# A change to a kernel

A Trainium2 kernel in Tile. Each change is traced through the code before it is run; then its result is given, and at the end why.

## The inputs

From the reference program:

~~~python
D_MODEL = 1024
BATCH = 1
SEQ = 256
DEPTH = 2
N_EVEN = (DEPTH + 1) // 2
N_ODD = DEPTH // 2
N_VRES = max(N_EVEN - 1, 0)
MIX_HALF = D_MODEL // 2
RW_WIDTH = MIX_HALF
RW_HEAD_DIM = 64
RW_HEADS = RW_WIDTH // RW_HEAD_DIM
RW_DECAY_RANK = 64
RW_ICLR_RANK = 64
RW_GATE_RANK = 128
RW_VRES_RANK = 32
RW_SHIFT_COLS = 3 * RW_WIDTH + RW_DECAY_RANK + RW_ICLR_RANK + RW_GATE_RANK
RW_SPLITS = (RW_WIDTH, 2 * RW_WIDTH, 3 * RW_WIDTH, 3 * RW_WIDTH + RW_DECAY_RANK,
             3 * RW_WIDTH + RW_DECAY_RANK + RW_ICLR_RANK)
RW_LN_EPS = 64e-5
POOL_WIDTH = MIX_HALF
POOL_WINDOWS = (2, 4, 8, 16)
POOL_GROUPS = len(POOL_WINDOWS)
POOL_GROUP_DIM = POOL_WIDTH // POOL_GROUPS
EVEN_IN = RW_SHIFT_COLS + POOL_WIDTH
EVEN_MIX = RW_WIDTH + POOL_WIDTH
DA_WIDTH = MIX_HALF
DA_HEAD_DIM = 64
DA_VALUE_DIM = 2 * DA_HEAD_DIM
DA_HEADS = DA_WIDTH // DA_VALUE_DIM
DA_QK_COLS = DA_HEADS * 2 * DA_HEAD_DIM
ROPE_THETA = 10000.0
Q_BLOCK = 128
SUBLN_EPS = 1e-5
S5_WIDTH = MIX_HALF
def setup_inputs(seed=0):
    out = dict(first_inputs(seed))
    for name, value in second_inputs(seed + 1).items():
        if name != "x":
            out[name + "_2"] = value
    return out
def setup_inputs(seed=0):
    import zlib
    import numpy as np
    out = dict(_drawn_inputs(seed))
    spreads = {}
    factors = {'rw_a0': 2.94,
     'rw_ln_g': 3.434,
     'rw_ln_b': 2.908,
     'da_q_norm': 4.146,
     'da_k_norm': 6.255,
     'da_lam_q1': 3.899,
     'da_lam_k1': 5.083,
     'da_subln': 4.423,
     's5_a_re': 64.0,
     's5_a_im': 24.928,
     's5_log_step': 23.016,
     's5_b_re': 25.064,
     's5_b_im': 30.112,
     's5_c_re': 25.528,
     's5_c_im': 28.512,
     'moe_b_group': 3.385,
     'moe_b_expert': 3.596,
     'conv_b_2': 3.132,
     'd_skip_2': 6.34,
     'ssd_norm_w_2': 4.168,
     'norm_ffn_w_2': 2.98,
     'final_norm_w_2': 8.259}
    for name, (base, spread) in spreads.items():
        noise = np.random.default_rng([zlib.crc32(name.encode()), seed]).standard_normal(out[name].shape)
        drawn = base * np.exp(spread * noise) if base else spread * noise
        out[name] = jnp.asarray(drawn.astype(out[name].dtype))
    for name, factor in factors.items():
        out[name] = (out[name] * factor).astype(out[name].dtype)
    return out
~~~

## The kernel

This version passes the check below. Parts that the changes do not touch are left out, as marked.

~~~python
import math
from contextlib import ExitStack
import numpy as np
import concourse.bass as bass
import concourse.tile as tile
from concourse import mybir
from concourse._compat import with_exitstack
F32 = mybir.dt.float32
F32R = mybir.dt.float32r
I32 = mybir.dt.int32
AF = mybir.ActivationFunctionType
OP = mybir.AluOpType
AX = mybir.AxisListType
T = 256
D = 1024
P = 128
NK = D // P
# ... lines 18 to 20 left out
WARM = dict(start=4, router=6, places=1)
# ... lines 22 to 24 left out
ENG = {
    "k2": "v", "t1": "v", "b00": "v", "b01": "v", "b10": "v", "b11": "v", "ar": "g", "bp": "g", "pl": "v",
# ... lines 27 to 51 left out
PSUM_BUFS = {"mm": 4, "sml": 4}
# ... lines 53 to 63 left out
class Stream:
    def __init__(self, ahead=2, then=lambda: None):
        self.items, self.loads, self.at, self.then = [], [], [], then
        self.ahead, self.done, self.loaded, self.mid = ahead, 0, 0, None
    def add(self, steps, load, mm, end):
        self.items.append((steps, load, mm, end))
        self.at += [(len(self.items) - 1, i) for i in range(steps)]
        return len(self.items)
    def step(self, n=1):
        for _ in range(2 * n - (self.mid is not None)):
            self.half()
    def half(self):
        self.products()
        self.then()
    def products(self):
        if self.mid:
            item, i = self.at[self.done]
            steps, _, _, end = self.items[item]
            for _ in self.mid:
                pass
            self.mid, self.loads[self.done] = None, None
# ... lines 85 to 90 left out
        self.mid = self.items[item][2](i, self.loads[self.done])
        next(self.mid)
    def prepare(self):
        while self.loaded < min(len(self.at), self.done + self.ahead + 1):
            if self.loaded == len(self.loads):
                item, i = self.at[self.loaded]
                self.loads.append(self.items[item][1](i))
            self.loads[self.loaded] = self.loads[self.loaded]()
            self.loaded += 1
    def fetch(self, n=None):
        for item, i in self.at[len(self.loads):n]:
            self.loads.append(self.items[item][1](i))
# ... lines 103 to 105 left out
class Model:
    def __init__(self, ctx, tc, I, out, taps=None):
        self.tc, self.nc, self.I, self.out = tc, tc.nc, I, out
# ... lines 109 to 111 left out
        self.cons = pool("cons", 1)
        self.wraw = pool("wraw", 3)
        self.wsp = pool("wsp", 3)
        self.act = pool("act", 1)
        self.sm = pool("sm", 2)
        self.ps = pool("ps", 1, space=bass.MemoryType.PSUM)
        self.n, self.halves = 0, {}
        self.dma = nc.sync.dma_start
        self.router, self.feeder, self.feeds, self.rest, self.ahead = None, None, [], None, None
# ... lines 121 to 137 left out
    def packed(self, name, parts):
        n = sum(w for _, w in parts)
        t = self.cons.tile([P, n], F32, tag="stage", name="c_" + name)
        self.dma(t, self.I["c_" + name])
# ... lines 142 to 145 left out
    def name(self, s):
        self.n += 1
        return f"{s}_{self.n}"
    def u8(self, shape, dt=F32):
        return self.act.tile(list(shape), dt, tag="u8", name=self.name("u8"), bufs=U8)
    def u4(self, shape, key, dt=F32):
        half = self.halves.pop(key, None)
        if half is None:
            t = self.u8([P, 2, 1024], dt)
            half, self.halves[key] = t[:, 0], t[:, 1]
        half = half[:, :int(np.prod(shape[1:]))]
        names = "abcd"[:len(shape) - 1]
        return half.rearrange("p (%s) -> p %s" % (" ".join(names), " ".join(names)), **dict(zip(names, shape[1:])))
    def blocks(self, n, dt=F32):
        out = []
        for b0 in range(0, n, 8):
            t = self.u8([P, min(8, n - b0), T], dt)
            out += [t[:, b, :] for b in range(t.shape[1])]
        return out
    def pairs(self, n):
        out = []
        for b0 in range(0, n, 4):
            t = self.u8([P, 2, min(4, n - b0), T], F32R)
            out += [(t[:, 0, b, :], t[:, 1, b, :]) for b in range(t.shape[2])]
        return out
    def s(self, tag, shape, dt=F32):
        n = int(np.prod(shape[1:])) * 4
        cls, bufs = SM_CLASS.get(tag) or (("s4", 5) if n > 2048 else ("s2", 6) if n > 1024 else ("s1", 9) if n > 256 else ("s0", 15))
        return self.sm.tile(list(shape), dt, tag=cls, name=self.name(tag), bufs=bufs)
    def psum(self, tag, shape=(P, 512)):
        return self.ps.tile(list(shape), F32, tag=tag, name=self.name("ps_" + tag), bufs=PSUM_BUFS[tag])
    def keep_warm(self, n, tag="sml", pin=False):
        ps = self.psum(tag)
        for i in range(n):
            ins = self.nc.tensor.matmul(ps[:, :3 * P], self.masks[:, 0], self.masks, start=True, stop=True)
            if pin and i == 0:
                self.tc.keep_in_program_order(ins)
# ... lines 183 to 185 left out
    def columns(self, name, vecs):
        nc = self.nc
        total = sum(n // P for _, _, _, n in vecs)
# ... lines 189 to 191 left out
        for _, ap, off, n in vecs:
            self.dma(rows[r:r + n // P], rows_of(ap, off, n // P))
            r += n // P
        pt = self.psum("mm")
        nc.tensor.transpose(pt[:, :total], rows[:total], self.ident[:total, :total])
        cols = self.cons.tile([P, total], F32, tag="cols_" + ("first" if name in ("even", "odd") else name), name="cols_" + name)
        nc.vector.tensor_copy(cols, pt[:, :total])
        out, r = {}, 0
        for nm, _, _, n in vecs:
            out[nm] = cols[:, r:r + n // P]
            r += n // P
        return out
    def rsqrt(self, out, src, scale, eps, shape):
        nc = self.nc
        t = self.s("rs_t", shape)
        nc.vector.tensor_scalar(t, src, scale, eps, op0=OP.mult, op1=OP.add)
        w = shape[-1]
        nc.gpsimd.tensor_tensor(out, t, self.mhalf[:, :w], op=OP.pow)
    def load_split(self, w, row0, nrow, col0, ncol, steps, first=False):
        nc, raw = self.nc, []
        def load(i):
# ... lines 213 to 217 left out
            src, after = raw[0][:, i % 2], i if first else None
            def split():
                both = self.wsp.tile([P, 2, nrow, ncol], F32R, tag="hl", name=self.name("whl"))
                hi, lo = both[:, 0], both[:, 1]
                ins = nc.scalar.activation(hi, src, AF.Copy)
                if after == 2:
                    self.tc.keep_in_program_order(ins)
                self.nsplit += 1
                eng = nc.gpsimd if after in (0, 1) or self.on_pool and self.nsplit % self.on_pool == 0 else nc.vector
# ... lines 227 to 230 left out
    def split(self, hi, lo, src):
        self.nc.scalar.activation(hi, src, AF.Copy)
        self.nc.vector.tensor_tensor(lo, src, hi.bitcast(F32), op=OP.subtract)
    def mm3(self, out, wt, xt, start, stop, x_first=False, pin=False):
# ... lines 235 to 239 left out
        for i, (a, b) in enumerate(prods):
            ins = nc.tensor.matmul(out, a, b, start=start and i == 0, stop=stop and i == 2)
            if pin and i == 0:
                self.tc.keep_in_program_order(ins)
    def item_t(self, w, col0, x, evac, ncol=512, pin=True, first=False):
        kt = 1024 // ncol
        nb, st = ncol // P, {}
        def mm(i, hl):
            if i == 0:
                st["ps"] = [self.psum("mm") for _ in range((nb + 1) // 2)]
# ... lines 250 to 262 left out
        return steps, self.load_split(w, 0, kt, col0, ncol, steps, first), mm, end
    def item_n(self, w, col0, x, evac, row0=0, nk=None, pin=True):
        st = {}
        nk = nk or w.shape[0] // P
        def mm(i, hl):
            if i == 0:
                st["ps"] = [self.psum("mm") for _ in range(2)]
# ... lines 270 to 279 left out
        return nk // KT, self.load_split(w, row0, KT, col0, 512, nk // KT), mm, lambda: None
    def squares(self, t, col0, ncol, eng=None):
# ... lines 282 to 286 left out
        if eng is None:
            nc.scalar.activation(scr, v, AF.Square, scale=1.0 / 32, accum_out=part)
# ... lines 289 to 296 left out
    def norm_t(self, gain, warm=0):
        nc = self.nc
        xT = self.pairs(NK)
        self.keep_warm(warm, "mm", pin=True)
        pts = [self.psum("sml") for _ in range(NK // 2)]
        for t in range(2):
# ... lines 303 to 305 left out
            for k in range(NK):
# ... lines 307 to 309 left out
        for k in range(NK):
            src = pts[k // 2][:, k % 2 * T:(k % 2 + 1) * T]
            hi, lo = xT[k]
            g = gain[:, k:k + 1]
            nc.scalar.activation(hi, src, AF.Copy, scale=g)
            nc.vector.scalar_tensor_tensor(lo, src, g, hi.bitcast(F32), op0=OP.mult, op1=OP.subtract)
        return xT
    def add_x(self, col0, ncol=512, last=True):
        nc = self.nc
        def evac(t, ps):
            nc.vector.tensor_tensor(self.x[:, t, col0:col0 + ncol], self.x[:, t, col0:col0 + ncol], ps, op=OP.add)
            if last and self.feeder:
                self.feeds.append([self.feeder(t, col0 // 512), 0])
            if last and (self.router or not self.feeder):
# ... lines 324 to 332 left out
    def quarters(self, feeder):
        self.feeds = [[feeder(t, half), 1] for half in range(2) for t in range(2)]
# ... lines 335 to 337 left out
    def begin(self):
        self.drain()
        if self.rest:
            self.feeds.append([self.rest, 1])
            self.rest = None
    def turner(self, cc, gain, xT):
        banks = {}
        def turn(t, half):
            if not xT:
                xT.extend(self.pairs(NK))
            if t == 0:
                banks[half] = [self.psum("sml") for _ in range(2)]
            for j in range(4):
                k, o = 4 * half + j, j % 2 * T + t * P
                self.nc.tensor.transpose(banks[half][j // 2][:, o:o + P], self.x[:, t, k * P:(k + 1) * P], self.ident)
            yield 2
            for j in range(4 * t):
                k = 4 * half + j
                src, (hi, lo), g = banks[half][j // 2][:, j % 2 * T:(j % 2 + 1) * T], xT[k], cc[gain][:, k:k + 1]
                self.nc.scalar.activation(hi, src, AF.Copy, scale=g)
                self.nc.vector.scalar_tensor_tensor(lo, src, g, hi.bitcast(F32), op0=OP.mult, op1=OP.subtract)
            for u in range(2 * t):
                self.squares(u, half * 512, 512, self.nc.vector if u and half else None)
        return turn
    def scales(self):
        rr = [self.rstd(t) for t in range(2)]
        pr = self.psum("sml")
        for t in range(2):
            self.nc.tensor.matmul(pr[:, t * P:(t + 1) * P], rr[t].to_broadcast([P, P]), self.ident, start=t == 0, stop=t == 1)
        rb = self.cons.tile([P, T], F32, tag="rb", name=self.name("rb"))
        self.nc.scalar.activation(rb, pr[:, :T], AF.Copy)
        return rr, rb
    def moe_ahead(self, l):
        nc, I = self.nc, self.I
        gcol = self.s("gcol", [P, NK])
        nc.sync.dma_start(gcol, I["norm_ffn_g"][l].rearrange("(j p) -> p j", j=NK))
        wr = self.s("wr", [P, NK, 36])
        nc.sync.dma_start(wr[:, :, 0:4], I["moe_w_group"][l].rearrange("(j p) g -> p j g", j=NK))
        nc.sync.dma_start(wr[:, :, 4:36], I["moe_w_expert"][l].rearrange("(j p) g -> p j g", j=NK))
        nc.vector.tensor_tensor(wr, wr, gcol.unsqueeze(2).to_broadcast([P, NK, 36]), op=OP.mult)
        br = self.s("br", [P, 36])
        nc.sync.dma_start(br[:, 0:4], bcast(I["moe_b_group"], l * 4, 4))
        nc.sync.dma_start(br[:, 4:36], bcast(I["moe_b_expert"], l * 32, 32))
# ... lines 381 to 387 stand in the diff
            next(weights[0])
# ... lines 389 to 403 stand in the diff
                             stop=t == 1 and half == 1 and j == 3, skip_group_check=True)
    def moe(self, l, ahead=None, middle=None, after=None):
        nc, I, tc = self.nc, self.I, self.tc
        V, G, A, E = nc.vector, nc.gpsimd, nc.scalar, nc.tensor
        if not ahead:
            ahead = self.moe_ahead(l)
# ... lines 410 to 421 stand in the diff
            V.scalar_tensor_tensor(lg[:, t], pl[:, t * 36:t * 36 + 36], rr[t], br, op0=OP.mult, op1=OP.add)
        def top(v, n):
            m = self.s("tp_m", [P, 2])
            V.tensor_reduce(m, v, axis=AX.X, op=OP.max)
            c = self.s("tp_c", [P, 2, n])
            for t in range(2):
                V.scalar_tensor_tensor(c[:, t], v[:, t], m[:, t:t + 1], self.falling[:, :n], op0=OP.is_ge, op1=OP.mult)
            mi = self.s("tp_i", [P, 2])
            V.tensor_reduce(mi, c, axis=AX.X, op=OP.max)
# ... lines 431 to 433 left out
        self.keep_warm(WARM["router"], pin=True)
# ... lines 435 to 442 left out
        V.tensor_tensor(eq, other, mine, op=OP.is_equal)
        V.tensor_tensor(cmp[:, :, :, 0:8], other, mine, op=OP.is_gt)
        V.tensor_tensor(cmp[:, :, :, 8:16], eq, self.earlier.unsqueeze(1).to_broadcast([P, 2, 8, 8]), op=OP.mult)
        rank = self.s("rank", [P, 2, 8])
        V.tensor_reduce(rank, cmp, axis=AX.X, op=OP.add)
        both = self.s("both", [P, 2, 8])
        V.tensor_scalar(both, rank, 1.5, None, op0=OP.is_lt)
        def by_expert(dst, src):
            V.tensor_tensor(dst.rearrange("p t (g e) -> p t g e", g=4), src.unsqueeze(2).to_broadcast([P, 2, 4, 8]),
# ... lines 452 to 457 stand in the diff
        E.matmul(pp[:, 32:64], self.ones, mk[:, 0, :], start=False, stop=True, skip_group_check=True)
        self.keep_warm(WARM["places"], pin=True)
        pos = self.s("pos", [P, 2, 32])
        V.scalar_tensor_tensor(pos, pp[:, :64].rearrange("p (t e) -> p t e", t=2), 1.0, mk, op0=OP.add, op1=OP.mult)
        ge = self.s("ge", [P, 2, 4])
        V.tensor_tensor(ge, lg[:, :, 0:4], gm.unsqueeze(2).to_broadcast([P, 2, 4]), op=OP.subtract)
        oh1, oh2, e2 = (self.s(n, [P, 2, 8]) for n in ("oh1", "oh2", "e2"))
        m1, m2 = self.s("m1", [P, 2]), self.s("m2", [P, 2])
        V.tensor_scalar(oh1, rank, 0.5, None, op0=OP.is_lt)
        V.tensor_tensor(oh2, both, oh1, op=OP.subtract)
        V.tensor_reduce(m1, es, axis=AX.X, op=OP.max)
        V.tensor_tensor(e2, es, oh2, op=OP.mult)
        V.tensor_reduce(m2, e2, axis=AX.X, op=OP.add)
        ex = self.s("ex", [P, 2])
        V.tensor_tensor(ex, m2, m1, op=OP.subtract)
        A.activation(ge, ge, AF.Exp)
        A.activation(ex, ex, AF.Exp)
        gate = self.s("gate", [P, 2, 32])
        def gates():
# ... lines 477 to 487 left out
            by_expert(gate, oh1)
        over = {}
        def beyond():
# ... lines 491 to 494 left out
            V.tensor_reduce(cmax, pc[:, 0:32], axis=AX.X, op=OP.max)
            cint = over["n"] = self.s("cint", [P, 1], I32)
            V.tensor_copy(cint, cmax)
            gov = over["gates"] = self.s("gov", [P, 2, 32])
            V.tensor_scalar(gov, pos, float(SLOTS + 1), None, op0=OP.is_ge)
            V.tensor_tensor(gov, gov, gate, op=OP.mult)
        def check():
            self.overflowing(l, over["n"], h, over["gates"])
# ... lines 503 to 517 stand in the diff
        tags = [t for t, m in enumerate(parts) for _ in range(m)]
        pools = ((self.act, "u8", U8), (self.wraw, "w", None), (self.wsp, "hl", None))
        while True:
            for t in tags:
                pl, tag, bufs = pools[t]
                yield lambda shape: pl.tile(list(shape), F32, tag=tag, name=self.name("wx"), **({"bufs": bufs} if bufs else {}))
    def overflowing(self, l, cint, h, gov):
        nc, tc = self.nc, self.tc
        n = nc.values_load(cint[0:1, 0:1], min_val=0, max_val=T)
        with tc.If(n > SLOTS):
            halves = [self.s("ov_x", [P, 4, T]) for _ in range(2)]
            hT = [halves[j // 4][:, j % 4] for j in range(NK)]
            for j0 in range(0, NK, 2):
                pt = self.psum("mm")
# ... lines 532 to 539 left out
    def expert_weights(self, l, g, tiles, last=False, between=None):
        nc, I = self.nc, self.I
        ee = range(GROUP * g, GROUP * g + GROUP)
        wg, wu, wd = [], [], []
        def load(shape, src):
            w = next(tiles)(shape)
            nc.sync.dma_start(w, src)
            return w
        def loads():
            for to, name in ((wg, "moe_w_gate"), (wu, "moe_w_up")):
                for i in range(2):
                    to.append([load([P, 4, 512], I[name][l, e].rearrange("(p j) f -> p j f", j=NK)[:, i * 4:(i + 1) * 4, :]) for e in ee])
                    yield
            for c in range(2):
                if last and c and between:
                    between()
                if last:
                    wd.append([load([P, 4, 512], slab(I["moe_w_down"][l, e], 0, 4, c * 512, 512)) for e in ee])
                else:
                    wd.append([load([P, 2, D], I["moe_w_down"][l, e, c * 2 * P:(c + 1) * 2 * P].rearrange("(p i) d -> p i d", i=2)) for e in ee])
                yield
        down = (lambda c, m, a: wd[c][a][:, m, :]) if last else (lambda c, m, a: wd[m // 2][a][:, m % 2, c * 512:(c + 1) * 512])
        return loads(), wg, wu, down
    def expert_group(self, g, weights, h, pos, gate, meanwhile, last):
        nc = self.nc
        loads, wg, wu, wd = weights
        for _ in () if meanwhile else loads:
            pass
        mine = slice(GROUP * g, GROUP * g + GROUP)
        rows = [slice(a * SLOTS, (a + 1) * SLOTS) for a in range(GROUP)]
        oh = self.s("oh", [P, 2, GROUP, SLOTS])
        for t in range(2):
# ... lines 572 to 578 stand in the diff
            pg = self.psum("sml")
            for j in range(j0, j0 + 4):
                o = (j - j0) * P
# ... lines 582 to 591 stand in the diff
                    nc.tensor.matmul(out[r, :], xe[:, k, r], w[k // 4][a][:, k % 4, :], start=k == 0, stop=k == NK - 1,
# ... lines 593 to 598 stand in the diff
        for t in range(2):
            nc.tensor.matmul(po[:, T:T + GROUP], oh2[:, t, :], gate[:, t, mine],
                             start=t == 0, stop=t == 1)
        ohT = self.s("ohT", [P, T], F32R)
        nc.vector.tensor_copy(ohT, po[:, :T])
        sg, sj = self.s("sg", [P, 1]), self.s("sj", [P, GROUP])
        nc.vector.scalar_tensor_tensor(sj, po[:, T:T + GROUP], 1.0, self.own, op0=OP.mult, op1=OP.mult, accum_out=sg)
        pu = self.psum("mm")
        every(pu, wu)
# ... lines 608 to 612 left out
        for m in range(4):
            nc.tensor.transpose(pt[:, m * P:(m + 1) * P], sl[:, m * P:(m + 1) * P] if last else rows_[:, m // 2, m % 2], self.ident)
        hid = self.s("hid", [P, 4, P])
        nc.scalar.activation(hid, pt.rearrange("p (m s) -> p m s", m=4), AF.Copy)
        y_hi = self.s("y_hi", [P, 1024], F32R)
        y_lo = self.s("y_lo", [P, 1024], F32R)
        def down(*cs):
            pys = [self.psum("mm") for _ in cs]
# ... lines 621 to 624 left out
            for c, py in zip(cs, pys):
                sc = slice(c * 512, (c + 1) * 512)
                nc.scalar.activation(y_hi[:, sc], py, AF.Copy, scale=sg)
                nc.vector.scalar_tensor_tensor(y_lo[:, sc], py, sg, y_hi[:, sc].bitcast(F32), op0=OP.mult, op1=OP.subtract)
        def scatter(c):
            sc = slice(c * 512, (c + 1) * 512)
            for t in range(2):
# ... lines 632 to 634 left out
                self.add_x(c * 512, last=last)(t, pz)
# ... lines 636 to 638 left out
            self.feeder = feeder
            yield -1
        if last:
            down(0)
            scatter(0)
            down(1)
            return end(self.feeder)
        down(0, 1)
        scatter(0)
# ... lines 648 to 654 stand in the diff
                nc.sync.dma_start(w, I[name][l].rearrange("e (p j) f -> e p j f", j=NK)[bass.ds(e, 1), :, j, :].rearrange("a p f -> (a p) f"))
                for m in range(4):
                    nc.tensor.matmul(pss[i][m // 2][:, (m % 2) * T:(m % 2 + 1) * T], w[:, m * P:(m + 1) * P], hT[j],
                                     start=j == 0 and m % 2 == 0, stop=j == NK - 1 and m % 2 == 1, skip_group_check=True)
        hid = self.s("ov_h", [P, 4, T])
        for b in range(2):
            g = pss[0][b].rearrange("p (a t) -> p a t", a=2)
            nc.scalar.activation(hid[:, 2 * b:2 * b + 2, :], g, AF.Silu)
            nc.vector.tensor_tensor(hid[:, 2 * b:2 * b + 2, :], hid[:, 2 * b:2 * b + 2, :],
                                    pss[1][b].rearrange("p (a t) -> p a t", a=2), op=OP.mult)
        for c in range(2):
            sc = slice(c * 512, (c + 1) * 512)
            py = [self.psum("sml") for _ in range(2)]
# ... lines 668 to 676 left out
        I = self.I
# ... lines 678 to 687 left out
    def even(self, then):
        nc, I = self.nc, self.I
        V, G, A, E = nc.vector, nc.gpsimd, nc.scalar, nc.tensor
# ... lines 691 to 710 left out
        def shifted(dst, ps, b):
            A.activation(dst, ps, AF.Copy, scale=cc["om"][:, b:b + 1])
# ... lines 713 to 729 left out
        def evac_pool(m, ps):
            if m == 0:
                pool_in.append(self.u4([P, 4, T], "y"))
            A.activation(pool_in[0][:, m, :], ps, AF.Copy)
        n_p = st.add(*self.item_t(w_in, 1792, normed, evac_pool, pin=False))
        for row0, y in ((512, lambda: pooled), (0, lambda: [tuple(v[:, b] for v in mixed) for b in range(4)])):
            for s0 in range(2):
                n_out = st.add(*self.item_n(I["even_w_out"][0], s0 * 512, y, self.add_x(s0 * 512, last=row0 == 0), row0, 4, pin=False))
# ... lines 738 to 741 left out
        gates, keys = [], []
        def gated(b):
            if b == 0:
                gates.extend(self.u4([P, 4, T], "g") for _ in range(2))
            LG, BG = gates
# ... lines 747 to 756 left out
            A.activation(g, pg[:, :T], AF.Copy)
            V.scalar_tensor_tensor(BG[:, b, :], t3, cc["ln_b"][:, b:b + 1], g, op0=OP.add, op1=OP.mult)
            A.activation(LG[:, b, :], g, AF.Copy, scale=cc["ln_g"][:, b:b + 1])
        def pooling(*gs):
            if not pooled:
                pooled.extend(self.pairs(4))
            for g in gs:
                u = pool_in[0][:, g, :]
                s = u
                for k in range(g + 1):
                    n = self.s("pl", [P, T])
                    sh = 1 << k
                    eng["pl"].tensor_tensor(n[:, sh:], s[:, sh:], s[:, :T - sh], op=OP.add)
                    A.activation(n[:, :sh], s[:, :sh], AF.Copy)
# ... lines 771 to 779 left out
                A.activation(hi, pp[:, :T], AF.Copy, scale=cc["ps"][:, g:g + 1])
                V.scalar_tensor_tensor(lo, pp[:, :T], cc["ps"][:, g:g + 1], hi.bitcast(F32), op0=OP.mult, op1=OP.subtract)
        UV, MV = [], []
        def tokens(m):
# ... lines 784 to 796 left out
            A.activation(uv[0:64, 1], p4[0:64], AF.Copy)
            UV.append(uv.rearrange("p q h b i -> p q (h b) i"))
        def alone(m):
# ... lines 800 to 805 left out
            A.activation(mv, pm.rearrange("p (h s) -> p h s", h=8), AF.Copy)
            MV.append(mv)
        left = dict(t=2, m=2, g=4, p=4)
        def do(what):
            for w in what:
                if w == "s":
                    st.step()
                elif w == "h":
                    st.half()
# ... lines 815 to 824 left out
        def rest(what):
# ... lines 826 to 830 left out
        for b in range(4):
            sq = self.s("sq", [P, T])
            A.activation(sq, kT[:, b, :], AF.Square, scale=cc["k_k"][:, b:b + 1])
# ... lines 834 to 839 left out
        for b in range(4):
            A.activation(kk[:, b, :], kT[:, b, :], AF.Copy, scale=cc["k_k"][:, b:b + 1])
        def spread(vals):
# ... lines 843 to 846 left out
            A.activation(row[0:2], pt[0:2], AF.Copy)
# ... lines 848 to 862 left out
        ep, en = (self.u4([P, 4, T], "e") for _ in range(2))
        A.activation(en, logc, AF.Exp, scale=math.exp(-0.5))
        A.activation(ep, logc, AF.Exp, scale=-math.exp(-0.5))
        pc = self.s("pc", [P, 4, 4])
        A.activation(pc, ep.rearrange("p b (c t) -> p b c t", c=4)[:, :, :, 63], AF.Copy)
        k2 = self.u4([P, 4, T], "r")
        keys.append(k2)
        for b in range(4):
            A.activation(k2[:, b, :], aT[:, b, :], AF.Identity, scale=cc["k_a"][:, b:b + 1], bias=cc["oka"][:, b:b + 1])
# ... lines 872 to 874 left out
        BK = [self.u4([P, 4, 2, 2, 64], "bk") for _ in range(2)]
        AR = [self.u4([P, 4, 2, 2, 64], "ar") for _ in range(2)]
        two = lambda v: v.rearrange("p b (q t) -> p b q t", q=2)
        for m in range(2):
# ... lines 879 to 889 left out
            A.activation(ar[:, :, :, 0], two(kkn)[:, :, :, 0], AF.Copy, scale=-1.0)
# ... lines 891 to 893 left out
        for c in range(4):
            m, q = divmod(c, 2)
            sc = self.u4([P, 2, 4, P], "sc")
            for hh in range(2):
                own = self.s("bkown", [P, 4, P])
                A.activation(own, flat(BK[m][:, :, q]), AF.Copy, scale=sel[hh])
# ... lines 900 to 906 left out
        at = self.u4([P, 2, 4, P], "v")
        for m in range(2):
# ... lines 909 to 913 left out
            A.activation(at[:, m], p.rearrange("p (b j) -> p b j", b=4), AF.Copy)
# ... lines 915 to 935 left out
        def apart(dst, src):
            for q in range(2):
                A.activation(dst[:, :, 64 * q:64 * q + 64], src, AF.Copy, scale=sel[q])
        do(PLAN["sc_end"])
        X, XT, acc = [], [], []
        for m in range(2):
# ... lines 942 to 949 left out
            acc.append(self.psum("mm"))
            E.matmul(acc[m], self.ident, all8(XT[m]), start=True, stop=True, skip_group_check=True)
        for i in range(1, 6):
# ... lines 953 to 959 left out
            for m in range(2):
# ... lines 961 to 963 left out
                A.activation(XT[m], by8(acc[m]), AF.Copy)
        do(PLAN["post"])
        rest("tmgp")
        HT = self.u4([P, 2, 4, 2, 64], "hg")
        GG = self.u4([P, 2, 8, 64], "hg")
        for m in range(2):
# ... lines 970 to 977 left out
            A.activation(HT[:, m], ph.rearrange("p (b q t) -> p b q t", b=4, q=2), AF.Copy)
            do(PLAN["gg%d" % m])
        def headnorm(m):
# ... lines 981 to 994 left out
            eng["yc"].tensor_tensor(yc, yc, gates[0][:, :, tok], op=OP.mult)
            yield
            V.tensor_tensor(yc, yc, spread(rv), op=OP.mult)
            eng["yb"].tensor_tensor(yc, yc, gates[1][:, :, tok], op=OP.add)
# ... lines 999 to 1003 left out
        mixed.extend(self.u4([P, 4, T], "mx", F32R) for _ in range(2))
        for c in range(4):
            do(PLAN["ch%d" % c])
            if c == 3:
                st.fetch()
                after = then()
# ... lines 1010 to 1047 left out
            A.activation(yT[:, :, c * 64:(c + 1) * 64], py[:, :T].rearrange("p (b t) -> p b t", b=4), AF.Copy)
# ... lines 1049 to 1057 left out
        return after
    def odd_consts(self):
        nc, I, c = self.nc, self.I, self.cons
# ... lines 1061 to 1065 left out
        self.dma(nrm[:, 0, :], bcast(I["da_q_norm"], 0, 64))
        self.dma(nrm[:, 1, :], bcast(I["da_k_norm"], 0, 64))
# ... lines 1068 to 1077 left out
        for i, nm in enumerate(("da_lam_q1", "da_lam_k1", "da_lam_q2", "da_lam_k2")):
            self.dma(lv[:, i], bcast(I[nm], 0, 64))
# ... lines 1080 to 1087 left out
        self.dma(sub, bcast(I["da_subln"], 0, P))
        nc.vector.tensor_scalar(sub, sub, 1.0 - lam_init, None, op0=OP.mult)
        return cc
    def sincos(self, out_s, out_c, x, n):
# ... lines 1092 to 1102 left out
        nc.scalar.activation(h, r, AF.Sin, scale=0.5)
# ... lines 1104 to 1106 left out
    def s5_prep(self, cc):
        nc, I = self.nc, self.I
        N = 16
        V = nc.vector
        t_ = lambda n: self.s("s5_" + n, [P, N])
        are, aim = t_("are"), cc["aim"]
        V.tensor_scalar(are, cc["are"], -1e-4, None, op0=OP.min)
# ... lines 1114 to 1116 left out
        V.tensor_tensor(E, are, dt, op=OP.mult)
        V.tensor_tensor(th, aim, dt, op=OP.mult)
# ... lines 1119 to 1121 left out
        nc.scalar.activation(em1, E, AF.Tanh, scale=0.5)
        V.tensor_scalar(den, em1, -1.0, 1.0, op0=OP.mult, op1=OP.add)
        V.reciprocal(den, den)
        V.scalar_tensor_tensor(em1, em1, 2.0, den, op0=OP.mult, op1=OP.mult)
# ... lines 1126 to 1129 left out
        V.tensor_tensor(nr, em1, cs, op=OP.mult)
        V.scalar_tensor_tensor(nr, h, -2.0, nr, op0=OP.mult, op1=OP.add)
        V.tensor_tensor(ni, rho, sn, op=OP.mult)
        yield
        m2, x1 = t_("m2"), t_("x1")
        V.tensor_tensor(m2, are, are, op=OP.mult)
        V.tensor_tensor(x1, aim, aim, op=OP.mult)
        V.tensor_tensor(m2, m2, x1, op=OP.add)
        V.reciprocal(m2, m2)
        cr, ci = t_("cr"), t_("ci")
        V.tensor_tensor(cr, nr, are, op=OP.mult)
        V.tensor_tensor(x1, ni, aim, op=OP.mult)
        V.tensor_tensor(cr, cr, x1, op=OP.add)
        V.tensor_tensor(cr, cr, m2, op=OP.mult)
        V.tensor_tensor(ci, ni, are, op=OP.mult)
        V.tensor_tensor(x1, nr, aim, op=OP.mult)
        V.tensor_tensor(ci, ci, x1, op=OP.subtract)
        V.tensor_tensor(ci, ci, m2, op=OP.mult)
        yield
        lr = t_("lr")
        V.tensor_tensor(lr, rho, cs, op=OP.mult)
        fr, fi = t_("fr"), t_("fi")
        V.tensor_tensor(fr, cr, lr, op=OP.mult)
        V.tensor_tensor(x1, ci, ni, op=OP.mult)
        V.tensor_tensor(fr, fr, x1, op=OP.subtract)
        V.tensor_tensor(fi, cr, ni, op=OP.mult)
        V.tensor_tensor(x1, ci, lr, op=OP.mult)
        V.tensor_tensor(fi, fi, x1, op=OP.add)
# ... lines 1158 to 1160 left out
        for i, nm in enumerate(("s5_c_re", "s5_c_im")):
            cl = self.s("s5_cl", [P, 4, 64])
            self.dma(cl, I[nm][0].rearrange("(b n) c p -> (n c) b p", b=4))
# ... lines 1164 to 1186 left out
        for dst, nm in ((bre, "s5_b_re"), (bim, "s5_b_im")):
            self.dma(dst, I[nm][0].rearrange("(n a) p c -> (a p) n c", a=2))
# ... lines 1189 to 1255 left out
    def odd(self, cc, xT, then):
        nc, I = self.nc, self.I
        V, G, A, E = nc.vector, nc.gpsimd, nc.scalar, nc.tensor
# ... lines 1259 to 1264 left out
        def rotate(which):
            def evac(t, ps):
# ... lines 1267 to 1269 left out
                for g in range(8):
                    A.activation(sq, p3[:, g, :], AF.Square, scale=sc[0][t], accum_out=ss[:, g:g + 1])
# ... lines 1272 to 1285 left out
        def turned():
            for which, t, a in rotated:
# ... lines 1288 to 1290 left out
                for m, d in enumerate(qkT[which]):
                    A.activation(d[:, :, t * P:(t + 1) * P], pt.rearrange("p (h t) -> p h t", h=4), AF.Copy,
                                 scale=1.0 if which else self.sel[:, m:m + 1])
# ... lines 1294 to 1296 left out
        st.add(*self.item_n(w_in, 1024, normed, lambda t, ps: A.activation(v[:, t, :], ps, AF.Copy, scale=sc[0][t])))
# ... lines 1298 to 1306 left out
        for row0, x in ((512, shl), (0, ahl)):
            for s0 in range(2):
                n_out = st.add(*self.item_n(I["odd_w_out"][0], s0 * 512, lambda x=x: x, self.add_x(s0 * 512, last=row0 == 0), row0, 4))
        yield st
        uT = self.u4([P, 4, 2, P], "uk")
        qkT = [[self.u4([P, 4, T], ("qq", "uk")[which]) for _ in range(2 - which)] for which in range(2)]
# ... lines 1313 to 1320 left out
        def do(what):
            for w in what:
                if w == "s":
                    st.step()
                elif w == "h":
                    st.half()
# ... lines 1327 to 1336 left out
        keep = self.tc.keep_in_program_order
        pos = {}
        def scores(qb, h):
# ... lines 1340 to 1349 left out
            for m in range(2):
                A.activation(sc[:, m, :], pq[:, m, :n], AF.Exp, scale=0.125, bias=mx[:, m:m + 1], accum_out=sm[:, m:m + 1])
# ... lines 1352 to 1354 left out
            for m in range(2):
                A.activation(dz[:, m], self.ident, AF.Copy, scale=sm[:, m:m + 1])
            return sc, dz
        def values(qb, h, sc, dz):
# ... lines 1359 to 1367 left out
            A.activation(aT, pt[:, :n], AF.Copy)
            return aT
        def weigh(qb, h, aT):
            if h == 0:
                pos[qb] = self.psum("mm")
            po = pos[qb]
# ... lines 1374 to 1390 left out
        def attended(qb, o):
# ... lines 1392 to 1396 left out
            cols = slice(qb * P, (qb + 1) * P)
            for h, (hi, lo) in enumerate(ahl):
                ph = pt[:, h * P:(h + 1) * P]
                A.activation(hi[:, cols], ph, AF.Copy)
                V.tensor_tensor(lo[:, cols], ph, hi[:, cols].bitcast(F32), op=OP.subtract)
# ... lines 1402 to 1421 left out
    def s5_steps(self, cc, uT, zT, zf):
        nc = self.nc
        V, G, A, E = nc.vector, nc.gpsimd, nc.scalar, nc.tensor
        keep = self.tc.keep_in_program_order
        live = {}
        def turn(*ns):
            pbs = [self.psum("sml") for _ in ns]
# ... lines 1429 to 1458 left out
        def project(bp):
            ps = self.psum("mm")
# ... lines 1461 to 1511 left out
    def row_bcast(self, out, cols):
        for t in range(2):
            self.nc.tensor.matmul(out[:, t * P:(t + 1) * P], cols[:, t:t + 1].to_broadcast([P, P]), self.ident,
                                  start=t == 0, stop=t == 1)
    def inv_rms(self, yT, n, eps):
# ... lines 1517 to 1524 left out
        for t in range(2):
            ins = nc.tensor.matmul(pq[:, t:t + 1], s1[:, t * P:(t + 1) * P], self.ones[:, :1], start=t == 0, stop=t == 1)
            if t == 0:
                self.tc.keep_in_program_order(ins)
# ... lines 1529 to 1534 left out
        nc.scalar.activation(rb, pr[:, :T], AF.Copy)
        yield rb
    def second(self, cc, xT):
        st = Stream(then=self.tick)
        todo = [(f, l, n + str(l)) for l in range(2) for f, n in ((self.hybrid, "nm"), (self.ffn, "nf"))]
        stage = self.hybrid(0, cc, st, xT, lambda: cc.update(self.second_consts()))
# ... lines 1541 to 1543 left out
        for i, (f, l, gain) in enumerate(todo):
            self.feeder = None
            if i < 3:
                f, l, gain = todo[i + 1]
                xT = []
                after = f(l, cc, st, xT)
                next(after)
                self.feeder = self.turner(cc, gain, xT)
            for _ in stage:
                pass
            stage = after
            self.tap(("hm%d", "ff%d")[i % 2] % (i // 2), self.x)
        yield
    def hybrid(self, l, cc, st, xT, consts=lambda: None):
        nc, I = self.nc, self.I
        V, G, A, E = nc.vector, nc.gpsimd, nc.scalar, nc.tensor
        keep = self.tc.keep_in_program_order
# ... lines 1561 to 1589 left out
        def values_evac(s0):
            def evac(t, ps):
                if s0 % 2 == 0:
                    v[t, s0 // 2] = self.u4([P, 1024], "v%d" % (s0 // 2))
                A.activation(v[t, s0 // 2][:, (s0 % 2) * 512:(s0 % 2 + 1) * 512], ps, AF.Copy, scale=sca[0][t])
# ... lines 1595 to 1614 left out
        def ret_evac(s0):
            def evac(m, ps):
                if s0 == 0 and m == 0:
                    o_ret.extend(self.blocks(8))
                A.activation(o_ret[s0 * 4 + m], ps, AF.Copy)
            return evac
        strict, tri = self.masks[:, 1, :], self.masks[:, 0, :]
        def conv(b, dst, key):
            def evac(m, ps):
# ... lines 1624 to 1627 left out
                A.activation(acc, ps, AF.Identity, scale=cw[3][:, b + m:b + m + 1], bias=cc["cb%d" % l][:, b + m:b + m + 1])
# ... lines 1629 to 1646 left out
        def gate(s0):
# ... lines 1648 to 1652 left out
        for s0 in range(4):
            n_gate = proj(11296 + s0 * 512, gate(s0))
# ... lines 1655 to 1705 left out
        xn += self.pairs(NK)
        for k in range(NK):
# ... lines 1708 to 1835 left out
        last = None
        for g in range(4):
            st.step()
            if last:
                finish(*last)
# ... lines 1841 to 1862 left out
            last = g, ysT, ir
        st.step()
        finish(*last)
        self.on_pool = 0
        st.through(n_out)
    def ssd_dt(self, l, cc, xT, sc):
        nc, I = self.nc, self.I
        V, A, E = nc.vector, nc.scalar, nc.tensor
        raw = self.s("dt_w", [P, NK, 32])
        nc.sync.dma_start(raw, slab(I["w_in_2"][l], 0, NK, 11264, 32))
        hi, lo = self.s("dt_h", [P, NK, 32], F32R), self.s("dt_l", [P, NK, 32], F32R)
# ... lines 1874 to 1876 left out
        for k in range(NK):
            self.mm3(pd[0:32, :T], (hi[:, k], lo[:, k]), xT[k], start=k == 0, stop=k == NK - 1, pin=k == 0)
        dT = self.s("dt_t", [P, T])
        A.activation(dT[0:32], pd[0:32, :T], AF.Copy)
# ... lines 1881 to 1889 left out
        V.tensor_tensor(e, e, z, op=OP.min)
        A.activation(e, e, AF.Exp)
        V.tensor_scalar(z, z, 0.0, None, op0=OP.max)
# ... lines 1893 to 1919 left out
    def ffn(self, l, cc, st, xT):
        nc, I = self.nc, self.I
# ... lines 1922 to 1924 left out
        def gate(s0):
# ... lines 1926 to 1941 left out
        for s0 in range(0, FB * P, 512):
            n = min(512, FB * P - s0)
            st.add(*self.item_t(w, s0, lambda: xT, gate(s0), n))
            st.add(*self.item_t(w, FB * P + s0, lambda: xT, up(s0, n), n))
        for s0 in range(2):
            last = st.add(*self.item_n(wd, s0 * 512, lambda: hid, self.add_x(s0 * 512)))
# ... lines 1948 to 1950 left out
        st.through(last)
    def second_consts(self):
        nc, I, c = self.nc, self.I, self.cons
# ... lines 1954 to 1958 left out
        nc.scalar.activation(self.strict_ones[:, 0], self.masks[:, 1], AF.Copy)
        nc.scalar.activation(self.strict_ones[:, 1], self.ones, AF.Copy)
# ... lines 1961 to 1979 left out
    def final(self, cc):
# ... lines 1981 to 1984 left out
        half = [slice(0, 512), slice(512, D)]
        y = [self.s("fy", [P, D]) for _ in range(2)]
        for t in range(2):
            nc.gpsimd.tensor_tensor(y[t][:, half[0]], self.x[:, t, half[0]], fin[:, half[0]], op=OP.mult)
        for t, r in enumerate([self.rstd(t) for t in range(2)]):
            nc.scalar.activation(y[t][:, half[0]], y[t][:, half[0]], AF.Copy, scale=r)
            nc.vector.scalar_tensor_tensor(y[t][:, half[1]], self.x[:, t, half[1]], r, fin[:, half[1]], op0=OP.mult, op1=OP.mult)
            for h in half:
                nc.sync.dma_start(o[:, t, h], y[t][:, h])
    def start(self):
# ... lines 1995 to 1997 left out
        self.keep_warm(WARM["start"], "mm")
    def shared(self):
        self.nc.sync.dma_start(self.masks, self.I["c_masks"])
        self.ones = self.const("ones", [P, P])
        t = self.const("places", [P, SLOTS + 4 + 64 + GROUP])
        self.iota, self.falling = t[:, :SLOTS], t[:, SLOTS:SLOTS + 4]
        self.earlier = t[:, SLOTS + 4:SLOTS + 68].rearrange("p (i j) -> p i j", i=8)
        self.own = t[:, SLOTS + 68:]
@with_exitstack
def tile_model(ctx, tc, I, out, stages=("even", "moe0", "odd", "moe1", "b2"), taps=None):
    m = Model(ctx, tc, I, out, taps)
# ... lines 2009 to 2019 stand in the diff
        prepared(m.second(cb, xT), m.turner(cb, "nm0", xT))
        yield
    def prepared(stage, turner):
        st = next(stage)
        after[:] = turner, lambda: st.fetch(2), stage
    def run(prep):
        if prep:
            for _ in prep:
                pass
            m.quarters(after[0])
        for _ in after[2]:
            pass
    xT, after = [], []
# ... lines 2033 to 2037 left out
    if "moe0" in stages:
        m.moe(0, m.ahead, odd_prep() if "odd" in stages else None, after)
# ... lines 2040 to 2043 left out
    xT, after = [], []
    if "moe1" in stages:
        m.moe(1, m.ahead, b2_prep() if "b2" in stages else None, after)
# ... lines 2047 to 2119 left out
~~~

## The check

Each version is built for the chip and then run in the instruction-level simulator with its race detector on. The run must end, and the outputs must be finite and agree with the reference within bounds. A version can fail by a data race, a semaphore race, a deadlock, NaN or inf, wrong values, a read of memory that it has not written, or a refusal by the build. The simulator fills memory that was never written with NaN and refuses most reads of bytes that still belong to an earlier tile. Tile gives a tile its slot at its first write; tiles of one tag take their slots in the order in which the code first writes them, while other ready work may be reordered; a deadlock over slots is found when the kernel is built.

## Change 1, to the kernel above

~~~diff
--- before.py
+++ after.py
@@ -381,7 +381,7 @@
         gain = self.s("gain", [P, D])
         nc.sync.dma_start(gain, bcast(I["norm_ffn_g"], l * D, D))
         rings = [self.ring(n, 3, 3) for n in RINGS]
-        self.router = wr, gain, self.psum("sml"), [self.s("xg", [P, NK, P]) for _ in range(2)]
+        self.router = wr, gain, self.psum("sml"), [self.s("xg", [P, NK, 64]) for _ in range(2)], self.u8([P, 2, NK, P])
         self.feeder = self.feed
         weights = self.expert_weights(l, 0, rings[0])
         for _ in range(AHEAD):
@@ -389,15 +389,15 @@
         return br, rings, weights
     def feed(self, t, half):
         nc = self.nc
-        wr, gain, pl, xg = self.router
+        wr, gain, pl, xg, _ = self.router
         cols = slice(half * 512, half * 512 + 512)
         pt = self.psum("mm")
         for j in range(4):
             nc.tensor.transpose(pt[:, j * P:(j + 1) * P], self.x[:, t, half * 512 + j * P:half * 512 + (j + 1) * P], self.ident)
         xt = self.s("xt", [P, 4, P])
         nc.scalar.activation(xt, pt.rearrange("p (j t) -> p j t", j=4), AF.Copy)
-        (nc.vector if half else nc.gpsimd).tensor_tensor(xg[t][:, :, half * 64:half * 64 + 64], self.x[:, t, cols].rearrange("q (p j) -> q j p", j=NK),
-                                gain[:, cols].rearrange("q (p j) -> q j p", j=NK), op=OP.mult)
+        if half == 0:
+            nc.gpsimd.tensor_tensor(xg[t], *(v.rearrange("q (p j) -> q j p", j=NK) for v in (self.x[:, t, cols], gain[:, cols])), op=OP.mult)
         yield 2
         for j in range(4):
             nc.tensor.matmul(pl[:, t * 36:t * 36 + 36], xt[:, j], wr[:, 4 * half + j, :], start=t == 0 and half == 0 and j == 0,
@@ -410,12 +410,14 @@
             self.quarters(self.feed)
         br, rings, weights = ahead
         self.drain()
-        _, _, pl, xg = self.router
+        _, gain, pl, xg, h = self.router
         self.router = None
         rr = [self.rstd(t) for t in range(2)]
-        h = self.u8([P, 2, NK, P])
         for t in range(2):
-            tc.keep_in_program_order(A.activation(h[:, t], xg[t], AF.Copy, scale=rr[t]))
+            tc.keep_in_program_order(A.activation(h[:, t, :, 0:64], xg[t], AF.Copy, scale=rr[t]))
+        def second_half(t):
+            tc.keep_in_program_order(V.scalar_tensor_tensor(h[:, t, :, 64:128], self.x[:, t, 512:].rearrange("q (p j) -> q j p", j=NK), rr[t],
+                                                            gain[:, 512:].rearrange("q (p j) -> q j p", j=NK), op0=OP.mult, op1=OP.mult))
         next(weights[0])
         lg = self.s("lg", [P, 2, 36])
         for t in range(2):
@@ -452,6 +454,7 @@
                             goh.unsqueeze(3).to_broadcast([P, 2, 4, 8]), op=OP.mult)
         mk = self.s("mk", [P, 2, 32])
         by_expert(mk, both)
+        second_half(0)
         pp = self.psum("sml")
         before = self.masks[:, 2, :]
         E.matmul(pp[:, 0:64], before, mk, start=True, stop=False, skip_group_check=True)
@@ -503,15 +506,15 @@
         n_groups = 32 // GROUP
         for g in range(n_groups):
             last = g == n_groups - 1
-            for _ in range(4 * (g >= 2)):
+            for _ in range(9 * (g >= 5)):
                 next(middle or iter(()), None)
             if last:
                 for _ in middle or ():
                     pass
                 self.feeder = after and after[0]
             if g:
-                weights = self.expert_weights(l, g, rings[l == 0 and bool(middle) and g >= 2], last, last and after and after[1])
-            self.rest = self.expert_group(g, weights, h, pos, gate, () if g else (gates, beyond, check), last)
+                weights = self.expert_weights(l, g, rings[l == 0 and bool(middle) and g >= 5], last, last and after and after[1])
+            self.rest = self.expert_group(g, weights, h, pos, gate, () if g else (lambda: second_half(1), gates, beyond, check), last)
         if not after:
             next(self.rest)
     def ring(self, *parts):
@@ -572,7 +575,7 @@
             nc.vector.tensor_tensor(oh[:, t], self.iota.unsqueeze(1).to_broadcast([P, GROUP, SLOTS]),
                                     pos[:, t, mine].unsqueeze(2).to_broadcast([P, GROUP, SLOTS]), op=OP.is_equal)
         oh2 = oh.rearrange("p t a s -> p t (a s)")
-        for f in meanwhile[:2]:
+        for f in meanwhile[:3]:
             f()
         xe = self.s("xe", [P, NK, P])
         for j0 in range(0, NK, 4):
@@ -582,10 +585,6 @@
                 for t in range(2):
                     nc.tensor.matmul(pg[:, o:o + P], h[:, t, j, :], oh2[:, t, :], start=j == j0 and t == 0, stop=j == j0 + 3 and t == 1)
             nc.scalar.activation(xe[:, j0:j0 + 4, :], pg.rearrange("p (a s) -> p a s", a=4), AF.Copy)
-        for f in meanwhile[2:]:
-            f()
-        for _ in loads:
-            pass
         def every(out, w):
             for k in range(NK):
                 for a, r in enumerate(rows):
@@ -593,6 +592,10 @@
                                      tile_position=(0, a * SLOTS))
         pg = self.psum("mm")
         every(pg, wg)
+        for f in meanwhile[3:]:
+            f()
+        for _ in loads:
+            pass
         po = self.psum("sml")
         for t in range(2):
             nc.tensor.transpose(po[:, t * P:(t + 1) * P], oh2[:, t, :], self.ident)
@@ -648,7 +651,7 @@
         scatter(1)
     def overflow(self, l, e, hT, gov):
         nc, I = self.nc, self.I
-        pss = [[self.psum("mm") for _ in range(2)] for _ in range(2)]
+        pss = [[self.psum(tag) for _ in range(2)] for tag in ("mm", "sml")]
         for j in range(NK):
             for i, name in enumerate(("moe_w_gate", "moe_w_up")):
                 w = self.s("ov_w", [P, 512])
@@ -2009,11 +2012,9 @@
     m.start()
     co, cb = {}, {}
     def odd_prep():
-        m.dma = m.nc.scalar.dma_start
         co.update(m.odd_consts())
         yield
         yield from m.s5_prep(co)
-        m.dma = m.nc.sync.dma_start
         prepared(m.odd(co, xT, (lambda: m.moe_ahead(1)) if 'moe1' in stages else (lambda: None)), m.turner(co, "nm", xT))
     def b2_prep():
         cb.update(m.columns("b2_nm", [("nm0", m.I["norm_mix_w_2"], 0, D)]))
~~~

### Trace

1. The diff, hunk by hunk.
- `moe_ahead`: `xg` shrinks to `[P, NK, 64]`; `h = self.u8([P, 2, NK, P])` is now created here and carried in `self.router`.
- `feed`: unpacks five names; `xg[t]` is written only for `half == 0`, on GpSimd.
- `moe` head: ScalarE writes `h[:, t, :, 0:64]`; new `second_half(t)` writes `h[:, t, :, 64:128]` on VectorE from `self.x`, `rr[t]`, `gain`.
- `second_half(0)` is called after `by_expert(mk, both)`.
- Group loop: `middle` advances 9 steps per group from g = 5, not 4 from g = 2; the ring switch moves to g >= 5; `meanwhile` gains `second_half(1)` in front.
- `expert_group`: `meanwhile[:3]` before the gather; `meanwhile[3:]` and `for _ in loads` move below `every(pg, wg)`.
- `overflow`: `pss` takes two "mm" and two "sml" banks, not four "mm".
- `odd_prep`: the swaps of `m.dma` go; those loads issue from the sync queue.

2. `xg` and the two halves of `h`. `xg[t]` is 8 × 64 × 4 = 2048 B; `n > 2048` is false, so unless `SM_CLASS` names it, it falls from "s4" to "s2" (6 bufs). `SM_CLASS` is not printed. With `cols = slice(0, 512)` the view `q (p j) -> q j p`, j = 8, is [P, 8, 64] and matches. Feature d = 8p + j: half 0 gives p = 0..63, `512:` gives p = 64..127. `second_half` forms (x · rr) · gain, the same product as before. Its operands are all SBUF starting at partition 0, two free dims, one pointer scalar: legal on VectorE.

3. Is all of `h` written before its first read? Order in the code: two ScalarE copies, `second_half(0)`, then `second_half(1)` in `meanwhile[:3]`, and only then `matmul(pg[:, o:o + P], h[:, t, j, :], oh2[:, t, :], ...)`. `add_x` changes `self.x` in `scatter`, later than both reads. The old `[:2]` ran `gates, beyond`; the new `[:3]` runs `second_half(1), gates, beyond`, and `[3:]` is `check`. All four parts are covered.

4. The moved `h` tile() call. The slot is given at the first write, which is still the ScalarE copy after `self.drain()`. The slot's lifetime is unchanged. `gain` (4096 B, "s4" by size) lives longer, to `second_half(1)`, while two `xg` tiles leave that class, which lowers its pressure.

5. Does `every(pg, wg)` find its weights listed once `for _ in loads` sits below it? `loads()` yields six times: `wg[0]`, `wg[1]`, `wu[0]`, `wu[1]`, `wd[0]`, `wd[1]`. `every` reads `w[k // 4][a]`: k = 0..3 index 0, k = 4..7 index 1, so two steps are needed.
- g >= 1: `meanwhile` is `()`, so `for _ in () if meanwhile else loads` drains all six at the top.
- g = 0: AHEAD steps in `moe_ahead`, plus `next(weights[0])` in `moe`, give AHEAD + 1. The value of AHEAD is left out; any value of 1 or more gives both `wg` entries.
- `every(pu, wu)` and `down` stand after the moved drain.

6. PSUM across the `If`. `check` now runs after `pg = self.psum("mm")` and `every(pg, wg)`. `pg` has no printed reader before `check`; its reader lies after `every(pu, wu)`, outside the block, so one "mm" slot of `PSUM_BUFS = {"mm": 4, "sml": 4}` is held through `tc.If(n > SLOTS)`. Inside, `pt = self.psum("mm")` rotates for the `hT` transposes over j0 = 0, 2, 4, 6 with three free slots. The old `pss` of four "mm" would need five; the new one needs 1 + 2 = 3 of 4.

7. "sml" inside `overflow`. `pss[1]` holds two. They are last read in the `for b in range(2)` loop, before `py = [self.psum("sml") for _ in range(2)]`. For c = 0 the peak is at most 2 + 2 = 4; for c = 1 `pss[1]` is released. Is any outer "sml" tile live across the block? `pl` is last read into `lg`, `pp` into `pos`, the gather banks into `xe`, `pc` into `cmax`, all written before `check`; `po` is first written after it. Even with one held, `py` only waits for the `pss[1]` readers, which do not depend on `py`: no cycle.

8. Written-bits. The Trainium skill, "PSUM — Partial Sum Buffer", states that a first matmul clears bits only in the bank holding its output, and that two groups open at once in one bank and quadrant cannot both use `first_mm`. The `pg` group closes at `stop=k == NK - 1` before the block, and `pss` are separate live tiles. Each `pss` bank gets `start=j == 0 and m % 2 == 0` once; the second half finds clear bits and overwrites. The tag change leaves this intact.

9. SBUF slots across the `If`. Before the change `oh`, `xe`, `h`, `pos`, `gate` and the first AHEAD + 1 weight loads were already live there, with the remaining loads after `check`; that order is kept. `xe` is now last read by `every(pu, wu)`, as before. `wg` tiles can be released earlier, which only helps the ring.

10. The `middle` schedule. For g < 5, `9 * (g >= 5)` is 0; from g = 5, nine steps per group; at `last`, `for _ in middle or ()` drains the rest, so `after[0]` is filled before `self.feeder = after and after[0]`. `next(..., None)` tolerates exhaustion. The ring index changes at the same g = 5 at which `s5_prep` starts, so `rings[0]` serves the groups before any prep tile exists. Nine steps a group may hold more prep tiles at once; RINGS, U8 and most of `s5_prep` are left out, so that count cannot be formed.

11. The queue change. The removed lines carried no waits; Tile derives each dependency from the tiles. The `odd_consts` and `s5_prep` loads now share the sync queue with the weight loads. Could a load waiting for a slot block one its releaser needs? In code order the prep steps for group g stand before `self.expert_weights(l, g, ...)`, and their slot releasers are earlier code. The Trainium skill, "DMA: Bandwidth & Descriptors", makes both SP and ACT hardware-descriptor queues, so legality is the same.

12. The pins. `keep_in_program_order` on `second_half` adds VectorE instructions whose inputs `rr[t]`, `gain`, `self.x` and the slot of `h` come from earlier code; the neighbours are `by_expert` and the `oh` compares, neither of which feeds it. No backward edge arises.

13. Weighing. No printed line leads to a fault. The riskiest new access is the "mm" bank `pg` held across the `If`, closed by `for tag in ("mm", "sml")`. Next come an AHEAD of 0 and a slot deadlock from the class change of `xg`, the longer life of `gain` or the denser prep, all resting on unprinted constants. The forecast is a pass, with a build-time deadlock as the main residual risk.

Verdict before the run: it passes the check (chance of passing: 66 in 100).

### Result

The version deadlocked.

~~~text
DeadlockException: Deadlock detected!
Tile wx_399_2479 (needed by I-2480, InstDMACopy from kernel.py::549) is waiting for a slot of tag 'w' of pool 'wraw' (bufs=3); all of that tag's slots are held by wx_290_1992, wx_291_1994, wx_292_1996.
Tile wx_402_2485 (needed by I-2486, InstDMACopy from kernel.py::549) is waiting for a slot of tag 'hl' of pool 'wsp' (bufs=3); all of that tag's slots are held by wx_293_1998, wx_369_2342, wx_370_2344.
Tile c_b2_7951 (needed by I-7952, InstDMACopy from kernel.py::141) is waiting for a slot of tag 'stage' of pool 'cons' (bufs=1); all of that tag's slots are held by c_odd_3333.
Tile ps_mm_332_2157 (needed by I-2154, BassTileConditionalBlock from kernel.py::530) is waiting for a slot of tag 'mm' of pool 'ps' (bufs=4); only 1 of that tag's slots is held (by ps_mm_329_2107), but this control-flow block can't start until as many are free as its body uses.
Tile wx_395_2471 (needed by I-2472, InstDMACopy from kernel.py::549) is waiting for a slot of tag 'u8' of pool 'act' (bufs=13); all of that tag's slots are held by u8_236_1736, wx_245_1753, wx_246_1755, wx_247_1757, wx_248_1759, wx_371_2346, wx_372_2348, wx_373_2350, wx_374_2352, wx_375_2354, wx_376_2356, wx_393_2467, wx_394_2469.
If the tiles on a line above must be live at the same time, raise bufs= for their tag or give some of them another tag.
  line 2117, in kernel: with tile.TileContext(nc) as tc:
~~~

## Trying a fix

The fourth `Tile` line of the message names the block at `tc.If(n > SLOTS)`. It needs `ps_mm_332`, while `ps_mm_329` holds one of the four "mm" slots. Change 1 moved `check` below `every(pg, wg)`, so `ps_mm_329` is `pg`, and its reader stands after the block. The body writes six "mm" tiles: four `pt` for j0 = 0, 2, 4, 6 and two in `pss`. Tile wants the slots that the body uses free before it starts, so rotation through three does not help. The weight-tile waits and `c_b2` are likely downstream. The repair tried here is to leave room for `pg`. Moving `pt` to "sml" leaves two "mm" tiles in the body, fitting beside `pg`, and keeps `check` behind the gate products.

~~~diff
--- before.py
+++ after.py
@@ -532,5 +532,5 @@
             hT = [halves[j // 4][:, j % 4] for j in range(NK)]
             for j0 in range(0, NK, 2):
-                pt = self.psum("mm")
+                pt = self.psum("sml")
                 for j in (j0, j0 + 1):
                     for t in range(2):
~~~

The printed body now asks for two "mm" slots, and three are free beside `pg`. Its "sml" use may reach all four, but the earlier "sml" tiles are read before the block and `po` is first written after it. Both tags are one bank wide, so `pt` keeps its shape. Left-out lines could hold another "mm" tile, and the nine prep steps from g = 5 could show a slot fault that this one hid. Chance of passing: 72 in 100.

The patched version passed the check.

The run confirms that the builder accepts the block with `pt` on "sml" and `pg` held, and that the outputs agree; the patched version was not run on a chip. The patch cures the fault for the check and keeps the whole change. It gives up "mm" banks for `pt`, so "sml" now serves ten body tiles. "The earlier "sml" tiles are read before the block" is inexact: the printed lines never read `ps` of `keep_warm`.

## Why change 1 failed

The deciding rule is the message's own: "this control-flow block can't start until as many are free as its body uses". Straight-line code would take the slots one after another, but a conditional block is scheduled as a unit.

In the kernel before the change, `check` stood above `pg = self.psum("mm")`, so no gate product had to outlive the block's start. Its body created eight "mm" tiles on a tag of four and passed, so the need stops at `bufs`. The objection is the builder's slot rule.

On a chip. The build stops while the instructions are being ordered, so no program exists and nothing reaches a chip.

The trace in hindsight. Step 6 found the place and closed it wrongly: "`pt = self.psum("mm")` rotates ... with three free slots" and "the new one needs 1 + 2 = 3 of 4". It assumed that a conditional block needs only its peak of live tiles, which no printed line shows. The question should have stayed open as the leading deadlock risk. Step 13 repeated the error: "closed by `for tag in ("mm", "sml")`". Its "No printed line leads to a fault" is false too: the printed lines hold `pg` across a block whose body creates six "mm" tiles. Step 7's "`py` only waits for the `pss[1]` readers ... no cycle" uses the same kind of count, though its tag was not refused. Of the residual risks it named, the class of `xg`, the life of `gain` and the denser prep all stand in the patched version, which passes.

To carry over. When a tile is first written before a `tc.If` and still has a use after it, count the tiles of that tag created in the body, up to the tag's `bufs`, against the slots left free, not just the peak that is live at once. The block may need all of them free before it starts.
